# A change to a kernel

A Trainium2 kernel in raw Bass. Each change is traced through the code before it is run; then its result is given, and at the end why.

## The inputs

From the reference program:

~~~python
D_MODEL = 1024
BATCH = 1
SEQ = 256
DEPTH = 2
CHUNK = 64
HG_HEADS = 4
HG_DK = 128
HG_W = HG_HEADS * HG_DK
RET_HEADS = 4
RET_DK = 128
RET_DV = 256
RET_QK = RET_HEADS * RET_DK
RET_V = RET_HEADS * RET_DV
ML_HEADS = 4
ML_DK = 128
ML_DV = 256
ML_QK = ML_HEADS * ML_DK
ML_V = ML_HEADS * ML_DV
CONV_W = 4
D_FF = 4 * D_MODEL
EPS = 1e-6
GATE_CAP = 15.0
ROPE_BASE = 10000.0
N_EVEN = (DEPTH + 1) // 2
N_ODD = DEPTH // 2
EVEN_IN = 4 * HG_W + 2 * RET_QK + 2 * RET_V
EVEN_OUT = HG_W + RET_V
ODD_IN = 2 * ML_QK + 2 * ML_V + 2 * ML_HEADS
DEPTH_2 = 1
DN_HEADS = 4
DN_HEAD_DIM = 128
DN_WIDTH = DN_HEADS * DN_HEAD_DIM
DN_CONV = 4
DN_CHUNK = 64
MB_HEADS = 8
MB_HEAD_DIM = 64
MB_WIDTH = MB_HEADS * MB_HEAD_DIM
MB_BLOCK = 256
MB_TOPK = 3
MB_QCHUNK = 32
N_BRANCH = 2
IN_COLS = 4 * DN_WIDTH + 2 * DN_HEADS + 4 * MB_WIDTH + N_BRANCH * D_MODEL
NORM_EPS = 1e-6
_drawn_inputs = setup_inputs
def setup_inputs(seed=0):
    out = dict(first_inputs(seed))
    for name, value in second_inputs(seed + 1).items():
        if name != "x":
            out[name + "_2"] = value
    return out
def setup_inputs(seed=0):
    import zlib
    import numpy as np
    out = dict(_drawn_inputs(seed))
    spreads = {}
    factors = {'hg_lower_bound': 2.918,
     'od_conv_b': 7.428,
     'g_pre_2': 8.0,
     'g_post_2': 8.0,
     'a_log_2': 5.963,
     'dn_norm_g_2': 8.0}
    for name, (base, spread) in spreads.items():
        noise = np.random.default_rng([zlib.crc32(name.encode()), seed]).standard_normal(out[name].shape)
        drawn = base * np.exp(spread * noise) if base else spread * noise
        out[name] = jnp.asarray(drawn.astype(out[name].dtype))
    for name, factor in factors.items():
        out[name] = (out[name] * factor).astype(out[name].dtype)
    return out
~~~

## The kernel

This version passes the check below. Parts that the changes do not touch are left out, as marked.

~~~python
from contextlib import ExitStack
import numpy as np
import concourse.bass as bass
import concourse.mybir as mybir
from concourse.alu_op_type import AluOpType as ALU
F32 = mybir.dt.float32
F32R = mybir.dt.float32r
BF16 = mybir.dt.bfloat16
ACT = mybir.ActivationFunctionType
AX = mybir.AxisListType.X
P = 128
T = 256
TT = T // P
D = 1024
DC = D // P
EPS = 1e-6
H = 4
# ... lines 18 to 21 left out
SPLIT = 4
NEG = -1e30
def plan_tiles():
# ... lines 25 to 31 left out
    def rows(name, w, r0, n):
        for i in range(n // 256):
            tiles.append((name, "C", w, r0 + 256 * i, 0))
    columns = dict(hf=512, hq=0, hi=1024, hg=1536, rq=2048, rk=2560, rv0=3072, rv1=3584, rg0=4096, rg1=4608)
# ... lines 36 to 68 left out
TILES = plan_tiles()
FIRST = {}
LAST = {}
# ... lines 72 to 74 left out
    LAST[_t[0]] = _n + 1
# ... lines 76 to 88 left out
def plan_lin():
# ... lines 90 to 97 left out
            if ada_summed(l, i):
                out.append("*" + ada_summed(l, i))
        return out
# ... lines 101 to 107 stand in the diff
_LIN = plan_lin()
LIN = {name.lstrip("*"): n for n, name in enumerate(_LIN)}
SPECIAL = {name[1:]: n for n, name in enumerate([g for g in _LIN if g[0] == "*"])}
# ... lines 111 to 117 left out
def constants():
    f = np.float32
    s, t = np.arange(P)[:, None], np.arange(P)[None, :]
    ident = np.eye(P, dtype=f)
    ones = np.ones((P, P), f)
# ... lines 123 to 127 left out
    dk = 128
# ... lines 129 to 138 left out
    at, out = 0, {}
# ... lines 140 to 154 left out
NCOL = _at
ROWS = ["n0post", "n0mpost", "n1post", "n1mpost", "bgate", "gpost"]
O_AT = dict(q=0, k=1024, v=2048, og=4096, w=6144, pt=7680, rows=9216, junk=13568, pre=15616, y=0)
# ... lines 158 to 173 stand in the diff
        def sb(name, shape, dt=F32):
            return ctx.enter_context(nc.sbuf_tensor(name, shape, dt))
        def sem(name):
            return ctx.enter_context(nc.semaphore(name))
# ... lines 178 to 182 left out
        h_hi = sb("h_hi", [P, 12, T], F32R)
        h_lo = sb("h_lo", [P, 12, T], F32R)
# ... lines 185 to 191 left out
        stat = sb("stat", [P, 160])
        ada_col = sb("ada_col", [P, 16])
        gat = sb("gat", [P, 80])
# ... lines 195 to 201 stand in the diff
            return cst[0:rows_, C_AT[name][0]:C_AT[name][1]]
        ident, ones = const_of("ident"), const_of("ones")
        def gate(name, n=8):
            return gat[:, GATE[name]:GATE[name] + n]
# ... lines 206 to 213 left out
        def own_blocks(ap, b, at=None):
            c = 64 * b if at is None else at
            return ap[64 * b:64 * b + 64, :].rearrange("p (n t) -> p n t", n=8)[:, :, c:c + 64]
        def by_tile(ap):
            return ap.rearrange("p (t h) -> p t h", t=TT)
# ... lines 219 to 232 left out
        tile_used = sem("tile_used")
        lin_special = sem("lin_special")
# ... lines 235 to 247 left out
        xx_ready = sem("xx_ready")
        ht_ready = sem("ht_ready")
# ... lines 250 to 256 stand in the diff
        gates_done = sem("gates_done")
        z_gate = sem("z_gate")
# ... lines 259 to 261 left out
        crow_done = sem("crow_done")
# ... lines 263 to 267 left out
        rows_ready = sem("rows_ready")
        conv_ready = sem("conv_ready")
        taps_ready = sem("taps_ready")
# ... lines 271 to 275 left out
        l2_done = sem("l2_done")
        erow_ready = sem("erow_ready")
# ... lines 278 to 281 left out
        p_done = sem("p_done")
        p_copied = sem("p_copied")
# ... lines 284 to 290 stand in the diff
        u_done = sem("u_done")
        v_ready = sem("v_ready")
# ... lines 293 to 317 left out
            def after(s, n=1):
                seen[s.name] = seen.get(s.name, 0) + n
                eng.wait_ge(s, seen[s.name])
            return after
        def filled(eng, name):
            if name in SPECIAL:
                eng.wait_ge(lin_special, SPECIAL[name] + 1)
            else:
                eng.wait_ge(tile_used, ORDINAL[LAST[name]])
        def pair(name):
            return lin[LIN[name] % 2]
        def freed(name):
            return lin_free[LIN[name] % 2]
        def read_out(eng, name):
            eng.wait_ge(freed(name), LIN[name] // 2 + 1)
# ... lines 333 to 360 left out
        def _(pool):
            pool.wait_ge(x_loaded[1], 16)
            pool.dma_start(msk[:, :], masks).then_inc(s_even, 16)
# ... lines 364 to 371 stand in the diff
                        pool.wait_ge(v_conv, o)
                    pool.wait_ge(s_even, 32)
# ... lines 374 to 387 left out
                pool.dma_start(rowbuf[:, :], rows[i:i + 1, :].to_broadcast([P, D])).then_inc(s_row, 16)
        @block.tensor
        def _(pe):
            after = counter(pe)
            late = []
            def open_pair(name):
                g = LIN[name]
                if g >= 2:
                    pe.wait_ge(lin_free[g % 2], g // 2)
# ... lines 397 to 399 left out
            def passes(dst, st_hi, st_lo, mv_hi, mv_lo, first, last):
                pe.matmul(dst, st_hi, mv_hi, start=first, stop=False)
                pe.matmul(dst, st_hi, mv_lo, start=False, stop=False)
                return pe.matmul(dst, st_lo, mv_hi, start=False, stop=last)
            def project_feature_major(name, halves=(0, 1)):
                if 0 in halves:
                    open_pair(name)
                for i in halves:
                    hi, lo = split_tile(FIRST[name] + i)
# ... lines 409 to 414 left out
            def project_token_major(name, halves=(0, 1), token_tiles=(0, 1)):
                if 0 in halves:
                    open_pair(name)
                for i in halves:
                    hi, lo = split_tile(FIRST[name] + i)
# ... lines 420 to 466 left out
            def transposes(names, src, first=0, to=None):
                for i, name in enumerate(names):
# ... lines 469 to 473 left out
                    mm.then_inc(lin_special, 1)
                late.extend(((first if to is None else to) + 4 * i, name) for i, name in enumerate(names))
            def norm_in(names):
                for t in range(TT):
                    after(xn_ready)
                    for i, name in enumerate(names):
# ... lines 480 to 485 left out
                        if t == TT - 1:
                            mm.then_inc(lin_special, 1)
                late.extend((4 * i, name) for i, name in enumerate(names))
            def turned(t, b, names, done, scaled=False):
# ... lines 490 to 495 left out
                for k in range(4 * b, 4 * b + 4):
                    at = LEAD["xs"] + t * D + k * P
                    src = arena[:, at:at + P] if scaled else x[:, t, k * P:(k + 1) * P]
                    mm = pe.transpose(pair(names[t])[:, k * P:(k + 1) * P], src, ident)
                mm.then_inc(xt_done, 1)
            def lead(name, names, done, scaled=False):
                def products(i, t, ks):
                    hi, lo = split_tile(FIRST[name] + i)
# ... lines 504 to 522 left out
                    turned(1, 0, names, done)
                    products(1, 0, range(4))
                    turned(1, 1, names, done)
# ... lines 526 to 535 stand in the diff
                for c in range(4):
                    for t in range(TT):
                        at = c * T + t * P
                        z = LEAD["z"] + t * 512 + c * P
                        mm = pe.transpose(pair(name)[:, at:at + P], arena[:, z:z + P], ident)
                mm.then_inc(lin_special, 1)
# ... lines 542 to 570 left out
            def ada_sum(name):
# ... lines 572 to 578 left out
                mm.then_inc(lin_special, 1)
# ... lines 580 to 664 left out
            accumulate_rows("ev_out", lambda c: chunk((c + 8) % 12), True, True, {1: last_heads},
                            first_turned(("n0c0", "n0c1"), 0))
            mlp(0, first_turned(("n1a0", "n1a1"), 1))
# ... lines 668 to 677 stand in the diff
            def gate_sums():
                after(sp_ready)
                at = GATE_ACC["sum"]
                tri = const_of("causal")[:, 0:P]
                for t in range(TT):
                    o = acc[:, at + 4 * t:at + 4 * t + 4]
                    if t == 1:
                        pe.matmul(o, ones, gate("sp")[:, 0:4], start=True, stop=False)
                    mm = pe.matmul(o, tri, gate("sp")[:, 4 * t:4 * t + 4], start=t == 0, stop=True)
                mm.then_inc(cum_done, 1)
            def turned_columns(at, src):
                for t in range(TT):
# ... lines 690 to 699 stand in the diff
                open_pair(name)
                for h in range(H):
                    sel = ident[0:H, h:h + 1].to_broadcast([H, P])
                    mm = pe.matmul(pair(name)[:, h * n:(h + 1) * n], sel, row(w, base)[:, t0:t0 + n], start=True, stop=True)
                mm.then_inc(lin_special, 1)
# ... lines 705 to 712 left out
            turned_columns(GATE_ACC["row"], stat[:, 56:64]).then_inc(crow_done, 1)
# ... lines 714 to 744 left out
            mm.then_inc(lin_special, 1)
# ... lines 746 to 756 left out
            def at(name, n=P, off=0):
                return arena[:, S_AT[name] + off:S_AT[name] + off + n]
            def srow(i):
                return row(i, S_AT["rows"])
            def fill(name, half):
                (project_feature_major if name in ("dk", "dq", "dv", "bq", "bk") else project_token_major)(name, (half,))
            def sum_squares(src):
                after(l2_sq)
                for i in range(8):
                    for b in range(2):
# ... lines 767 to 777 stand in the diff
            lead_turned("dk")
            fill("dq", 0)
# ... lines 780 to 817 stand in the diff
            fillers = [(n, i) for n in ("bk", "bv", "bz", "gd0") for i in range(2)]
            fill(*fillers[0])
# ... lines 820 to 864 left out
            mm.then_inc(lin_special, 1)
# ... lines 866 to 958 left out
        def _(act):
# ... lines 960 to 962 left out
            def link(ins):
                steps[0] += 1
                ins.then_inc(act_step, 1)
                act.wait_ge(act_step, steps[0])
            def split_until(n):
                for j in range(split_next[0], min(n, n_tiles)):
                    if is_ada(j):
                        continue
                    o = ORDINAL[j]
                    act.wait_ge(loaded[j % RAW], 16 * (j // RAW + 1))
                    if o >= SPLIT:
                        act.wait_ge(tile_used, o - SPLIT + 1)
                    act.copy(w_hi[:, o % SPLIT, :], raw[:, j % RAW, :]).then_inc(hi_done, 1)
                split_next[0] = max(split_next[0], min(n, n_tiles))
            def ahead(name):
                split_until(past(name, 3))
# ... lines 979 to 997 left out
            def boundary(name, names, gain, bias=None):
# ... lines 999 to 1008 left out
                def h_part(t, b):
                    after(xt_done)
                    for k in range(4 * b, 4 * b + 4):
                        ins = act.activation(h_hi[:, k, t * P:(t + 1) * P], pair(names[t])[:, k * P:(k + 1) * P], ACT.Identity,
                                             scale=gain(k), bias=0.0 if bias is None else bias(k))
# ... lines 1014 to 1043 left out
            def lead_out(name, t, func, scaled=True):
# ... lines 1045 to 1051 left out
                act.activation(arena[:, z:z + 512], acc[:, t * 512:(t + 1) * 512], func,
                               scale=r_of(t) if scaled else 1.0).then_inc(z_out, 1)
# ... lines 1054 to 1058 left out
            def to_h(names, gain, bias=None, dst=h_hi, first=0):
                for i, name in enumerate(names):
                    filled(act, name)
                    for c in range(4):
                        k = first + 4 * i + c
                        ins = act.activation(dst[:, k, :], pair(name)[:, c * T:(c + 1) * T], ACT.Identity,
                                             scale=gain(k), bias=0.0 if bias is None else bias(k))
# ... lines 1066 to 1125 left out
            def copy_out(name, dst, func=ACT.Copy):
                ahead(name)
                filled(act, name)
                act.activation(dst.rearrange("p (t c) -> p t c", t=TT) if len(dst.shape) == 2 else dst,
                               pair(name)[:, :].rearrange("p (t c) -> p t c", t=TT), func).then_inc(freed(name), 1)
# ... lines 1131 to 1177 left out
            def row(i, base=O_AT["rows"]):
# ... lines 1179 to 1189 left out
            def scaled_out(name, dst, func=ACT.Copy):
# ... lines 1191 to 1194 left out
                ins.then_inc(freed(name), 1)
# ... lines 1196 to 1201 left out
            act.activation(gate("z", 16), gate("z", 16), ACT.Tanh, scale=1 / 15.0).then_inc(tanh_done, 1)
            copy_out("mq", arena[:, O_AT["pre"]:O_AT["pre"] + 1024])
            after(abs_ready)
            act.activation(gate("e"), gate("mag"), ACT.Exp, scale=-1.0).then_inc(exp_ready, 1)
# ... lines 1206 to 1214 left out
            act.wait_ge(cols_read, 1)
            act.activation(stat[:, 72:80], stat[:, 64:72], ACT.Exp).then_inc(exp_ready, 1)
# ... lines 1217 to 1219 left out
            act.activation(w, w, ACT.Exp, scale=-1.0).then_inc(w_exp_ready, 1)
# ... lines 1221 to 1234 left out
            def at(name, n=1024, off=0):
                return arena[:, S_AT[name] + off:S_AT[name] + off + n]
            def srow(i):
                return row(i, S_AT["rows"])
# ... lines 1239 to 1249 left out
            act.activation(gate("e"), gate("mag"), ACT.Exp, scale=-1.0).then_inc(exp_ready, 1)
            split_until(LAST["dk"] + 4)
            conv_silu(S_AT["k"])
            act.wait_ge(silu_ready, 3)
# ... lines 1254 to 1279 stand in the diff
            act.wait_ge(v_conv, 3)
            silu(S_AT["v"])
            copy_out("bq", at("bq"))
            filled(act, "dvt")
            for i in range(8):
                ins = act.activation(at("vb", P, i * P), pair("dvt")[:, i * P:(i + 1) * P], ACT.Copy, scale=stat[:, 128 + i:129 + i])
            ins.then_inc(freed("dvt"), 1)
# ... lines 1287 to 1292 left out
            for l in range(2, 8):
                split_until(LAST["bq"] + 3 + l)
                after(p_done)
                if l < 7:
                    act.copy(at("Pm", 512), acc[:, 0:512]).then_inc(p_copied, 1)
                else:
                    act.copy(low("Pm", 1), acc[64:P, 0:512]).then_inc(p_copied, 1)
# ... lines 1300 to 1303 left out
            act.activation(at("wt", 512), acc[:, 512:1024], ACT.Copy, scale=-1.0).then_inc(wt_ready, 1)
            after(s_done)
            act.copy(at("S", 512), acc[:, 1024:1536]).then_inc(wt_ready, 1)
# ... lines 1307 to 1319 left out
            for g in range(3):
                filled(act, f"bt{g}")
                act.copy(at("pt", 1024, g * 1024), pair(f"bt{g}")[:, :]).then_inc(freed(f"bt{g}"), 1)
# ... lines 1323 to 1332 left out
        def _(dve):
# ... lines 1334 to 1336 left out
            def link(ins):
                steps[0] += 1
                ins.then_inc(dve_step, 1)
                dve.wait_ge(dve_step, steps[0])
            def split_until(n):
                for j in range(split_next[0], min(n, n_tiles)):
                    r = raw[:, j % RAW, :]
                    if is_ada(j):
                        i, part = int(TILES[j][0][3:]), TILES[j][4] // 512
                        dve.wait_ge(loaded[j % RAW], 16 * (j // RAW + 1))
                        if i >= 2 and part == 0:
                            dve.wait_ge(lin_special, SPECIAL[f"ada{i - 2}"] + 1)
                        a = ada_acc[:, i % 2, :]
                        for k in range(4):
                            w = r[:, k * 512:(k + 1) * 512]
                            ck = stat[:, 48 + 4 * part + k:49 + 4 * part + k]
                            if part == 0 and k == 0:
                                link(dve.tensor_scalar(a, w, ck, None, ALU.mult))
                            elif k < 3:
                                link(dve.scalar_tensor_tensor(a, w, ck, a, ALU.mult, ALU.add))
                            else:
                                dve.scalar_tensor_tensor(a, w, ck, a, ALU.mult, ALU.add).then_inc(tile_split, 1)
                                dve.wait_ge(tile_split, j + 1)
                        continue
                    o = ORDINAL[j]
                    dve.wait_ge(hi_done, o + 1)
                    hi = w_hi[:, o % SPLIT, :]
                    dve.tensor_tensor(w_lo[:, j % RAW, :], r, hi.bitcast(F32), ALU.subtract).then_inc(tile_split, 1)
                split_next[0] = max(split_next[0], min(n, n_tiles))
            def ahead(name):
                split_until(past(name, 3))
            def root(n, width):
                after(ss_ready)
                dve.tensor_scalar(stat[:, 16:16 + n], stat[:, 0:n], 1.0 / width, EPS, ALU.mult, ALU.add).then_inc(ms_ready, 1)
                after(sd_ready)
                link(dve.reciprocal(stat[:, 0:n], stat[:, 32:32 + n]))
            def after_squares(t):
                after(ss_ready)
                dve.tensor_scalar(stat[:, 16 + t:17 + t], stat[:, 2 * t:2 * t + 1], stat[:, 2 * t + 1:2 * t + 2], EPS * D,
                                  ALU.add, ALU.add).then_inc(ms_ready, 1)
# ... lines 1377 to 1383 left out
            def scales_in(t):
                after(ss_ready)
                tile_root(t)
                dve.tensor_scalar(arena[:, t * P:(t + 1) * P], ident, stat[:, 8 + t:9 + t], None, ALU.mult).then_inc(xn_ready, 1)
            def to_h(names, gain, bias=None, dst=(h_hi, h_lo), first=0):
                for i, name in enumerate(names):
                    for c in range(4):
# ... lines 1391 to 1393 left out
                        src = pair(name)[:, c * T:(c + 1) * T]
                        hi = dst[0][:, k, :].bitcast(F32)
                        lo = dst[1][:, k, :]
# ... lines 1397 to 1402 left out
                    ins.then_inc(freed(name), 1)
# ... lines 1404 to 1408 left out
            def updated(t):
                for c in range(2):
                    x_half = x[:, t, c * 512:(c + 1) * 512]
                    dve.scalar_tensor_tensor(x_half, gained(t, c), stat[:, 8 + t:9 + t], x_half, ALU.mult, ALU.add).then_inc(x_done, 1)
# ... lines 1413 to 1419 left out
            def boundary(name, names, gain, bias=None):
                row = rowbuf[:, :]
                def x_mean(t):
                    after(xx_ready, 2)
                    dve.tensor_scalar(stat[:, 18 + t:19 + t], stat[:, 4 + 2 * t:5 + 2 * t], stat[:, 5 + 2 * t:6 + 2 * t], EPS * D,
                                      ALU.add, ALU.add).then_inc(ms_ready, 1)
                def x_scale(t):
                    after(sd_ready)
# ... lines 1428 to 1439 stand in the diff
                    after(ht_hi)
                    ks = range(4 * b, 4 * b + 4)
                    def of(part, k):
                        return part[:, k, t * P:(t + 1) * P]
                    def src(k):
# ... lines 1445 to 1457 left out
                    ins.then_inc(ht_ready if b == 0 else freed(names[t]), 1)
# ... lines 1459 to 1498 left out
            def gate_weights(name):
                after(wg_hi_ready)
                w = col(name, 0, 64).rearrange("p (k m) -> p k m", k=DC)
                dve.tensor_tensor(wg_lo, w, wg_hi.bitcast(F32), ALU.subtract).then_inc(wg_ready, 1)
# ... lines 1503 to 1566 left out
            def keep(l):
# ... lines 1568 to 1578 left out
                src = acc[:, a:a + 512].rearrange("p (n t) -> p n t", n=8)
# ... lines 1580 to 1618 left out
            def scaled_heads(width, dst, heads, gate=None):
                for t in range(TT):
                    for h in heads:
                        i = t * H + h
                        src = acc[:, i * width:(i + 1) * width]
# ... lines 1624 to 1660 left out
            def mlp(l):
                ahead(f"up{l}_0")
                every = arena[:, LEAD["r"]:LEAD["r"] + T].rearrange("p (o t) -> p o t", o=1).to_broadcast([P, 4, T])
                for i in range(8):
# ... lines 1665 to 1671 left out
                    if i > 0:
                        filled(dve, name)
                        at = 8192 + (i % 2) * 1024
                        dve.scalar_tensor_tensor(arena[:, at:at + 1024].rearrange("p (c t) -> p c t", c=4),
                                                 pair(name)[:, :].rearrange("p (c t) -> p c t", c=4), 0.0, every,
                                                 ALU.max, ALU.mult).then_inc(freed(name), 1)
# ... lines 1678 to 1686 left out
            def ada_columns(i):
                filled(dve, f"ada{i}")
                p = pair(f"ada{i}")[:, 0:4]
                if i < 2:
                    dve.tensor_tensor(ada_col[:, 4 * i:4 * i + 4], p, col("bshift", 4 * i, 4), ALU.add).then_inc(freed(f"ada{i}"), 1)
                else:
                    j = 4 * (i - 2)
                    dst = ada_col[:, 8 + j:12 + j]
                    dve.tensor_tensor(dst, p, col("bscale", j, 4), ALU.add).then_inc(freed(f"ada{i}"), 1)
# ... lines 1696 to 1702 left out
            def row(i, base=O_AT["rows"]):
                return arena[0:H, base + i * T:base + (i + 1) * T]
            def conv(name, pre, dst, weight, chunk, taps=4):
                read_out(dve, name)
                for j in reversed(range(taps)):
                    o = taps - 1 - j
                    for b in range(4):
                        src = arena[:, pre + b * T:pre + (b + 1) * T - o]
# ... lines 1711 to 1719 left out
            def rest_of_log1p():
# ... lines 1721 to 1726 left out
                link(dve.tensor_scalar(sp, q2, 1.0 / 17, None, ALU.mult))
                for i in range(7, 0, -1):
                    link(dve.scalar_tensor_tensor(sp, sp, 1.0 / (2 * i + 1), q2, ALU.add, ALU.mult))
# ... lines 1730 to 1745 stand in the diff
            link(dve.tensor_scalar(by_tile(gate("src")), th[:, :, 4:8], -15.0, None, ALU.mult))
            magnitude()
            conv("mq", O_AT["pre"], O_AT["q"], "convw", 0)
            rest_of_log1p()
            dve.engine_nop().then_inc(sp_ready, 1)
            split_until(LAST["mq"] + 5)
            after(cum_done)
            link(dve.tensor_copy(gate("sum"), acc[:, GATE_ACC["sum"]:GATE_ACC["sum"] + 8]))
            dve.scalar_tensor_tensor(by_tile(stat[:, 56:64]), th[:, :, 0:4], 15.0, by_tile(gate("sum")), ALU.mult, ALU.add).then_inc(c_gate, 1)
# ... lines 1755 to 1758 left out
            dve.tensor_tensor(pre.rearrange("p (c t) -> p c t", c=4), pair("mk")[:, :].rearrange("p (c t) -> p c t", c=4), every,
                              ALU.mult).then_inc(freed("mk"), 1)
# ... lines 1761 to 1763 left out
            dve.tensor_tensor_scan(row(8), row(5), acc[0:H, GATE_ACC["row"]:GATE_ACC["row"] + T], 0.0, ALU.mult, ALU.max).then_inc(crow_ready, 1)
            split_until(LAST["mv0"] + 3)
            after(cols_done)
            dve.tensor_tensor(stat[:, 64:72], gate("sum"), acc[:, GATE_ACC["m"]:GATE_ACC["m"] + 8], ALU.subtract).then_inc(cols_read, 1)
            filled(dve, "mrow")
            w3 = arena[:, O_AT["w"]:O_AT["w"] + 1536].rearrange("p (h t) -> p h t", h=H)
            for h in range(H):
                src = pair("mrow")[:, h * T:(h + 1) * T]
                dve.tensor_scalar(w3[:, h, 0:T], src, stat[:, 56 + h:57 + h], 0.0, ALU.subtract, ALU.max)
                ins = dve.tensor_scalar(w3[:, h, T:T + P], src[:, P:T], stat[:, 60 + h:61 + h], 0.0, ALU.subtract, ALU.max)
            ins.then_inc(freed("mrow"), 1)
            read_out(dve, "mrow")
            dve.engine_nop().then_inc(w_diff_ready, 1)
# ... lines 1777 to 1786 left out
            dve.tensor_copy(stat[:, 80:88], pair("mden")[:, 0:8]).then_inc(freed("mden"), 1)
# ... lines 1788 to 1794 left out
            dve.tensor_scalar(stat[:, 16:24], stat[:, 16:24], 1.0 / 256, EPS, ALU.mult, ALU.add).then_inc(ms_ready, 1)
# ... lines 1796 to 1815 left out
            boundary("down1_7", ("n2a0", "n2a1"), lambda k: ada_col[:, 8 + k:9 + k], lambda k: ada_col[:, k:k + 1])
            def at(name, n=1024, off=0):
                return arena[:, S_AT[name] + off:S_AT[name] + off + n]
            def srow(i):
# ... lines 1820 to 1828 stand in the diff
            conv("dk", S_AT["pre"], S_AT["k"], "convd", 4)
            rest_of_log1p()
            ealog = gate("ealog", 4).rearrange("p (o h) -> p o h", o=1).to_broadcast([P, TT, 4])
            dve.scalar_tensor_tensor(by_tile(gate("sum")), by_tile(gate("sp")), -1.0, ealog, ALU.mult, ALU.mult).then_inc(sp_ready, 1)
            split_until(LAST["dk"] + 4)
            def over_blocks(m):
                return m.rearrange("p (o t) -> p o t", o=1).to_broadcast([P, 8, P])
            def lengths(reads):
                after(cols_done)
                dve.tensor_scalar(stat[:, 16:24], acc[:, 0:8], EPS, None, ALU.add).then_inc(cols_read, 1)
# ... lines 1839 to 1852 stand in the diff
                                        ALU.mult, ALU.add))
            g, less, whole, rest = (srow(i).rearrange("p (t a m) -> p t a m", t=TT, a=2) for i in (7, 8, 9, 2))
            def end(a):
                return g[:, :, a, 63:64].to_broadcast([H, TT, 64])
# ... lines 1857 to 1859 left out
            link(dve.tensor_tensor(whole[:, :, 1, :], g[:, :, 1, :], end(0), ALU.add))
            for a in range(2):
# ... lines 1862 to 1879 stand in the diff
                    for a in range(2):
                        c = h * T + t * P + a * 64
                        j = 96 + (a * TT + t) * H + h
                        ins = dve.tensor_scalar(at("D", 64, c), pair("drow")[:, c:c + 64], stat[:, j:j + 1], 0.0, ALU.subtract, ALU.min)
# ... lines 1884 to 1889 stand in the diff
                dve.tensor_scalar(at("kbg", P, h * P), pair("dkt")[:, i * P:(i + 1) * P], stat[:, 136 + h:137 + h], None, ALU.mult)
                ins = dve.tensor_scalar(at("ke", P, h * P), pair("dkt")[:, h * P:(h + 1) * P], stat[:, 112 + h:113 + h], None, ALU.mult)
            ins.then_inc(freed("dkt"), 1)
            read_out(dve, "dkt")
            dve.engine_nop().then_inc(kbg_ready, 1)
# ... lines 1895 to 1897 left out
            dve.tensor_tensor(at("qg", 512).rearrange("p (h t) -> p h t", h=H), q3,
                              pair("deg")[:, 0:512].rearrange("p (h t) -> p h t", h=H), ALU.mult).then_inc(freed("deg"), 1)
            read_out(dve, "deg")
            dve.engine_nop().then_inc(qg_ready, 1)
# ... lines 1902 to 1905 left out
            link(dve.tensor_tensor(at("at"), at("D"), at("beta"), ALU.mult))
            after(sc_done)
            dve.tensor_tensor(at("qk"), at("D"), acc[:, 1024:2048], ALU.mult)
            dve.tensor_tensor(at("at"), at("at"), acc[:, 0:1024], ALU.mult).then_inc(at_ready, 1)
# ... lines 1910 to 1912 left out
            dve.tensor_tensor(y8, over_blocks(ident), y8, ALU.subtract).then_inc(Y_ready, 1)
# ... lines 1914 to 1933 left out
            dve.tensor_tensor(at("grow"), pair("gate")[:, :], rowbuf[:, :], ALU.add).then_inc(freed("gate"), 1)
# ... lines 1935 to 1940 left out
            for g in range(2):
                after(bs_done)
                dve.scalar_tensor_tensor(at("s", 1536, g * 1536).rearrange("p (h t) -> p h t", h=4), sc[:, :, 0:384], 64 ** -0.5,
                                         blk, ALU.mult, ALU.add).then_inc(bs_ready, 1)
# ... lines 1945 to 1951 left out
            def gated(i, gate):
# ... lines 1953 to 1957 left out
                else:
                    own = acc[:, i * 1024:(i + 1) * 1024].rearrange("p (t c) -> p t c", t=TT)
                    link(dve.tensor_tensor(sig, own, sig, ALU.mult))
                    dve.tensor_tensor(mix, mix, sig, ALU.add).then_inc(mix_ready, 1)
# ... lines 1962 to 1987 left out
def _host_layout(i):
# ... lines 1989 to 2032 left out
    rows = np.stack([g[0, 1], g[0, 3], g[1, 1], g[1, 3], b[2 * D:], np.asarray(i["g_post_2"][0])])
# ... lines 2034 to 2046 left out
~~~

## The check

Each version is built for the chip and then run in the instruction-level simulator with its race detector on. The run must end, and the outputs must be finite and agree with the reference within bounds. A version can fail by a data race, a semaphore race, a deadlock, NaN or inf, wrong values, a read of memory that it has not written, or a refusal by the build. The simulator fills memory that was never written with NaN and refuses most reads of bytes that still belong to an earlier tile.

## Change 1, to the kernel above

~~~diff
--- before.py
+++ after.py
@@ -101,7 +101,7 @@
     g += mlp(0)
     g += ["n1a0", "n1a1", "*mq", "mk", "mv0", "mv1", "*mrow", "mo0", "*mden", "mo1", "*y1a", "*y1b"]
     g += mlp(1)
-    g += ["n2a0", "n2a1", "*dk", "dq", "dz", "*dkn", "dv", "*dqn", "*dbeta", "*drow", "*dkt", "bq",
+    g += ["n2a0", "n2a1", "*dk", "dq", "dz", "dv", "*drow", "*dbeta", "*dkt", "bq",
           "*deg", "*dvt", "bk", "bv", "bz", "gd0", "*gate", "gd1", "*dyt", "*bt0", "*bt1", "*bt2",
           "gm0", "*by", "gm1", "*byt", "*y2a", "*y2b"]
     return g
@@ -158,16 +158,16 @@
 S_AT = dict(k=0, q=1024, v=2048, bq=3072, qg=4096, vb=5120, D=6144, at=7168, X=8192, Y=9216, Pm=10240, am=11264,
             qk=13312, z=14336, rows=15360,
             pre=10240,
-            sqk=9216, sqq=8192, dia=6144, beta=8192,
+            sqk=9216, sqq=8192, beta=8192,
             kbg=4608, ke=16640, v0=8192, v1=8704, S=10240, wt=10752,
             bk=1024, bv=2048, bz=0, grow=15360, sig_gd0=7168, sig_gd1=6144,
             ydn=11264, s=8192, pt=11264, ymb=7168, mix=4096, sig_gm0=8192, sig_gm1=9216)
 ARENA = 17920
 E_AT = dict(qs=0, k=1024, b=2048, D=3072, Z0=4096, Z1=5120, scd=6144, sco=7168, vhg=7680, rq=8704, rk=9728,
             ghg=10752, rv=11776, gret=13824, swap_rq=13824, swap_rk=14848, even=15872, y=0, pt=3072, junk=4608)
-LEAD = dict(xs=8192, bias=4096, z=11264, diag=17408, r=17664)
+LEAD = dict(xs=8192, bias=4096, z=11264, r=17664)
 GATE = dict(z=0, src=16, mag=24, e=32, q=40, q2=48, sp=56, sum=64, ealog=72)
-GATE_ACC = dict(z=1536, sum=1552, m=1568, row=1664, brow=1024)
+GATE_ACC = dict(z=1536, sum=1568, m=1584, row=1664)
 SUMS = ["ev_out", "down0_7", "od_out", "down1_7", "out"]
 def build(nc, weights, cols, rows, const, const_even, masks, x_in, out, stop=None):
     with ExitStack() as ctx:
@@ -195,7 +195,8 @@
         arena = sb("arena", [P, ARENA])
         lin = [ctx.enter_context(nc.psum_tensor(f"lin{i}", [P, 1024], F32)) for i in range(2)]
         acc = ctx.enter_context(nc.psum_tensor("acc", [P, 2048], F32))
-        wg_hi, wg_lo = (h[:, 8, 0:64].rearrange("p (k m) -> p k m", k=DC) for h in (h_hi, h_lo))
+        wg = h_hi[:, 8, 0:128].rearrange("p (k a m) -> p k a m", k=DC, a=2)
+        wg_hi, wg_lo = wg[:, :, 0, :], wg[:, :, 1, :]
         def col(name, i=0, n=1, rows_=P):
             return colbuf[0:rows_, COL[name] + i:COL[name] + i + n]
         def const_of(name, rows_=P):
@@ -250,7 +251,6 @@
         lead_done = sem("lead_done")
         z_out = sem("z_out")
         r_done = sem("r_done")
-        rd_ready = sem("rd_ready")
         rb_done = sem("rb_done")
         r_ready = sem("r_ready")
         tanh_done = sem("tanh_done")
@@ -284,7 +284,8 @@
         lv_done = sem("lv_done")
         X_ready = sem("X_ready")
         Y_ready = sem("Y_ready")
-        diag_ready = sem("diag_ready")
+        length_ready = sem("length_ready")
+        norm_done = sem("norm_done")
         cols_done = sem("cols_done")
         cols_read = sem("cols_read")
         half_done = sem("half_done")
@@ -364,8 +365,8 @@
             pool.dma_start(arena[:, E_AT["even"]:E_AT["even"] + CE_W], const_even).then_inc(s_even, 16)
             for i in range({"even": 1, "mlp0": 2, "odd": 3, "mlp1": 4}.get(stop, 6)):
                 if i == 5:
-                    pool.wait_ge(taps_ready, 1)
                     for o in range(1, 4):
+                        pool.wait_ge(taps_ready, 1 + o)
                         at = S_AT["pre"] + (o - 1) * 1024
                         v, tap = (arena[:, a:a + 1024].rearrange("p (b t) -> p b t", b=4) for a in (S_AT["v"], at))
                         pool.tensor_tensor(v[:, :, o:T], v[:, :, o:T], tap[:, :, 0:T - o], ALU.add).then_inc(v_conv, 1)
@@ -526,10 +527,13 @@
                 products(1, 0, range(4, 8)).then_inc(lead_done, 1)
                 products(0, 1, range(8)).then_inc(tile_used, 1)
                 products(1, 1, range(8)).then_inc(tile_used, 1)
+            def column_as_row(out, j):
+                return pe.transpose(out, stat[:, j:j + 1].to_broadcast([P, P]), ident)
             def broadcast_r():
-                after(rd_ready)
-                pe.matmul(acc[:, 1024:1024 + T], ones, arena[:, LEAD["diag"]:LEAD["diag"] + T],
-                          start=True, stop=True).then_inc(rb_done, 1)
+                after(r_done, 2)
+                for t in range(TT):
+                    mm = column_as_row(acc[:, 1024 + t * P:1024 + (t + 1) * P], 10 + t)
+                mm.then_inc(rb_done, 1)
             def lead_turned(name):
                 after(z_out, 2)
                 open_pair(name)
@@ -668,10 +672,11 @@
             def gates():
                 after(wg_ready)
                 for t in range(TT):
-                    at = GATE_ACC["z"] + 8 * t
+                    at = GATE_ACC["z"] + 16 * t
                     for k in range(DC):
-                        h = [part[:, k, t * P:(t + 1) * P] for part in (h_hi, h_lo)]
-                        mm = passes(acc[:, at:at + 8], *h, wg_hi[:, k, :], wg_lo[:, k, :], k == 0, k == DC - 1)
+                        hi, lo = (part[:, k, t * P:(t + 1) * P] for part in (h_hi, h_lo))
+                        pe.matmul(acc[:, at:at + 16], hi, wg[:, k, :, :], start=k == 0, stop=False)
+                        mm = pe.matmul(acc[:, at:at + 8], lo, wg_hi[:, k, :], start=False, stop=k == DC - 1)
                 mm.then_inc(gates_done, 1)
             def row(i, base=O_AT["rows"]):
                 return arena[0:H, base + i * T:base + (i + 1) * T]
@@ -690,10 +695,10 @@
                     o = at + t * P
                     mm = pe.transpose(acc[0:H, o:o + P], src[:, 4 * t:4 * t + 4], ident)
                 return mm
-            def to_columns(which, base):
+            def to_columns(which, base, first=0):
                 for i, w in enumerate(which):
                     for t in range(TT):
-                        at = (i * TT + t) * H
+                        at = first + (i * TT + t) * H
                         mm = pe.transpose(acc[:, at:at + H], row(w, base)[:, t * P:(t + 1) * P], ident[0:H, 0:H])
                 mm.then_inc(cols_done, 1)
             def to_all_partitions(name, w, t0=0, n=T, base=O_AT["rows"]):
@@ -767,11 +772,22 @@
                         mm = pe.matmul(acc[64 * b:64 * b + 64, i:i + 1], at(src, 64, i * P + 64 * b), ones[:, 0:1],
                                        start=True, stop=True)
                 mm.then_inc(cols_done, 1)
-            def inverse_lengths(name):
+            def inverse_lengths():
+                after(length_ready)
+                for i in range(8):
+                    mm = column_as_row(acc[:, 1024 + i * P:1024 + (i + 1) * P], i)
+                mm.then_inc(norm_done, 1)
+            def head_transposes(name, src):
                 open_pair(name)
-                after(diag_ready)
-                for i in range(8):
-                    mm = pe.matmul(pair(name)[:, i * P:(i + 1) * P], ones, at("dia", P, i * P), start=True, stop=True)
+                for t in range(TT):
+                    for h in range(H):
+                        i = t * H + h
+                        mm = pe.transpose(pair(name)[:, i * P:(i + 1) * P], at(src, P, h * T + t * P), ident)
+                mm.then_inc(lin_special, 1)
+            def columns_as_rows(name, columns):
+                open_pair(name)
+                for i, j in enumerate(columns):
+                    mm = column_as_row(pair(name)[:, i * P:(i + 1) * P], j)
                 mm.then_inc(lin_special, 1)
             lead("dk", ("n2a0", "n2a1"), 3, True)
             gates()
@@ -780,38 +796,32 @@
             fill("dq", 1)
             sum_squares("sqk")
             after(sp_ready)
-            turned_columns(GATE_ACC["brow"], stat[:, 128:136])
             turned_columns(GATE_ACC["row"], gate("sum")).then_inc(crow_done, 1)
             fill("dz", 0)
-            inverse_lengths("dkn")
+            after(rows_ready)
+            inverse_lengths()
             fill("dz", 1)
             fill("dv", 0)
+            after(erow_ready)
+            to_columns((7, 8, 4, 3), S_AT["rows"], 512)
             after(cols_read)
             sum_squares("sqq")
+            after(cols_read)
+            columns_as_rows("drow", [96 + t * H + h for h in range(H) for t in range(TT)])
             fill("dv", 1)
-            inverse_lengths("dqn")
-            after(erow_ready)
+            after(l2_done)
+            inverse_lengths()
+            columns_as_rows("dbeta", [128 + t * H + h for h in range(H) for t in range(TT)])
+            head_transposes("dkt", "k")
             after(cols_read)
-            to_columns((7, 8, 4, 3), S_AT["rows"])
-            to_all_partitions("dbeta", 0, base=S_AT["rows"])
-            to_all_partitions("drow", 7, base=S_AT["rows"])
-            after(cols_read)
-            after(l2_done, 2)
+            after(l2_done)
             for i in range(8):
                 k = at("k", P, i * P)
                 pe.matmul(acc[:, i * P:(i + 1) * P], k, k, start=True, stop=True)
                 mm = pe.matmul(acc[:, 1024 + i * P:1024 + (i + 1) * P], k, at("q", P, i * P), start=True, stop=True)
             mm.then_inc(sc_done, 1)
-            def head_transposes(name, src):
-                open_pair(name)
-                for t in range(TT):
-                    for h in range(H):
-                        i = t * H + h
-                        mm = pe.transpose(pair(name)[:, i * P:(i + 1) * P], at(src, P, h * T + t * P), ident)
-                mm.then_inc(lin_special, 1)
-            head_transposes("dkt", "k")
             fill("bq", 0)
-            to_all_partitions("deg", 3, P, P, base=S_AT["rows"])
+            columns_as_rows("deg", [124 + h for h in range(H)])
             fill("bq", 1)
             after(silu_ready, 3)
             head_transposes("dvt", "v")
@@ -1254,26 +1264,28 @@
             act.activation(at("sqk"), at("k"), ACT.Square).then_inc(l2_sq, 1)
             copy_out("dq", at("pre", 1024, 1024))
             root_lengths()
-            after(crow_done, 2)
-            act.copy(srow(0), acc[0:H, GATE_ACC["brow"]:GATE_ACC["brow"] + T])
             split_until(LAST["dq"] + 4)
+            ahead("dz")
+            act.wait_ge(rows_ready, 1)
+            act.activation(srow(3), srow(9), ACT.Exp)
+            act.activation(srow(4), srow(2), ACT.Exp).then_inc(erow_ready, 1)
+            copy_out("dz", at("z"), ACT.Silu)
             conv_silu(S_AT["q"])
             act.wait_ge(silu_ready, 4)
             act.activation(at("sqq"), at("q"), ACT.Square).then_inc(l2_sq, 1)
-            copy_out("dz", at("z"), ACT.Silu)
-            act.wait_ge(rows_ready, 1)
-            act.activation(srow(3), srow(9), ACT.Exp)
-            act.activation(srow(4), srow(2), ACT.Exp).then_inc(erow_ready, 1)
             root_lengths()
             split_until(LAST["dz"] + 4)
             copy_out("dv", at("pre", 1024, 2048))
-            filled(act, "dbeta")
-            act.copy(at("beta"), pair("dbeta")[:, :]).then_inc(freed("dbeta"), 1)
-            for o in (0, 1, 2, 3):
+            def taps(o):
                 for b in range(4):
                     d = at("v", T, b * T) if o == 0 else at("pre", T, (o - 1) * 1024 + b * T)
                     ins = act.activation(d, at("pre", T, 2048 + b * T), ACT.Copy, scale=col("convd", (8 + b) * 4 + 3 - o))
-            ins.then_inc(taps_ready, 1)
+                ins.then_inc(taps_ready, 1)
+            taps(0)
+            filled(act, "dbeta")
+            act.copy(at("beta"), pair("dbeta")[:, :]).then_inc(freed("dbeta"), 1)
+            for o in range(1, 4):
+                taps(o)
             after(w_diff_ready)
             act.activation(at("D"), at("D"), ACT.Exp).then_inc(w_exp_ready, 1)
             split_until(LAST["dv"] + 4)
@@ -1428,12 +1440,7 @@
                     r = stat[:, 10 + t:11 + t]
                     dve.reciprocal(r, stat[:, 34 + t:35 + t]).then_inc(r_done, 1)
                     after(r_done)
-                    if bias is None:
-                        at = LEAD["diag"] + t * P
-                        ins = dve.tensor_scalar(arena[:, at:at + P], ident, r, None, ALU.mult)
-                        if t == 1:
-                            ins.then_inc(rd_ready, 1)
-                    else:
+                    if bias is not None:
                         at = LEAD["xs"] + t * D
                         dve.tensor_scalar(arena[:, at:at + D], x[:, t, :], r, None, ALU.mult).then_inc(xn_ready, 1)
                 def h_part(t, b):
@@ -1730,16 +1737,21 @@
                 link(dve.scalar_tensor_tensor(sp, sp, 1.0, q, ALU.add, ALU.mult))
                 link(dve.tensor_scalar(q2, gate("src"), 0.0, None, ALU.max))
                 link(dve.scalar_tensor_tensor(sp, sp, 2.0, q2, ALU.mult, ALU.add))
+            def add_gate_parts():
+                parts = acc[:, GATE_ACC["z"]:GATE_ACC["z"] + 32].rearrange("p (t a m) -> p t a m", t=TT, a=2)
+                z = by_tile(gate("z", 16))
+                link(dve.tensor_copy(z, parts[:, :, 1, :]))
+                link(dve.tensor_tensor(z, parts[:, :, 0, :], z, ALU.add))
             def magnitude():
                 src = gate("src")
                 dve.scalar_tensor_tensor(gate("mag"), src, -1.0, src, ALU.mult, ALU.max).then_inc(abs_ready, 1)
             link(dve.memset(row(5), 1.0))
             split_until(LAST["mq"] + 3)
             after(gates_done)
+            add_gate_parts()
             for t in range(TT):
-                at = GATE_ACC["z"] + 8 * t
-                ins = dve.scalar_tensor_tensor(gate("z", 16)[:, 8 * t:8 * t + 8], acc[:, at:at + 8], stat[:, 10 + t:11 + t],
-                                               col("gateb", 0, 8), ALU.mult, ALU.add)
+                z = gate("z", 16)[:, 8 * t:8 * t + 8]
+                ins = dve.scalar_tensor_tensor(z, z, stat[:, 10 + t:11 + t], col("gateb", 0, 8), ALU.mult, ALU.add)
             ins.then_inc(z_gate, 1)
             after(tanh_done)
             th = by_tile(gate("z", 16))
@@ -1820,9 +1832,10 @@
                 return row(i, S_AT["rows"])
             ahead("dk")
             after(gates_done)
+            add_gate_parts()
             z16 = by_tile(gate("z", 16))
             bias = col("dtb", 0, 8).rearrange("p (o h) -> p o h", o=1).to_broadcast([P, TT, 8])
-            dve.tensor_tensor(z16, by_tile(acc[:, GATE_ACC["z"]:GATE_ACC["z"] + 16]), bias, ALU.add).then_inc(z_gate, 1)
+            dve.tensor_tensor(z16, z16, bias, ALU.add).then_inc(z_gate, 1)
             dve.wait_ge(z_gate, 2)
             link(dve.tensor_copy(by_tile(gate("src")), z16[:, :, 4:8]))
             magnitude()
@@ -1839,14 +1852,10 @@
                 dve.wait_ge(cols_read, reads)
                 dve.engine_nop().then_inc(ms_ready, 1)
                 after(sd_ready)
-                link(dve.reciprocal(stat[:, 0:8], stat[:, 32:40]))
-                r8 = stat[:, 0:8].rearrange("p (n o) -> p n o", o=1).to_broadcast([P, 8, P])
-                dve.tensor_tensor(at("dia").rearrange("p (n t) -> p n t", n=8), over_blocks(ident), r8, ALU.mult).then_inc(diag_ready, 1)
-            def normalised(name, dst, scale):
-                filled(dve, name)
-                dve.scalar_tensor_tensor(at(dst), at(dst), scale, pair(name)[:, :], ALU.mult, ALU.mult).then_inc(freed(name), 1)
-                read_out(dve, name)
-                dve.engine_nop().then_inc(l2_done, 1)
+                dve.reciprocal(stat[:, 0:8], stat[:, 32:40]).then_inc(length_ready, 1)
+            def normalised(dst, scale):
+                after(norm_done)
+                dve.scalar_tensor_tensor(at(dst), at(dst), scale, acc[:, 1024:2048], ALU.mult, ALU.mult).then_inc(l2_done, 1)
             lengths(2)
             after(crow_done)
             link(dve.tensor_tensor_scan(srow(7), const_of("reset", H), acc[0:H, GATE_ACC["row"]:GATE_ACC["row"] + T], 0.0,
@@ -1862,18 +1871,15 @@
                 ins = dve.tensor_tensor(rest[:, :, a, :], end(1), less[:, :, a, :], ALU.subtract)
             ins.then_inc(rows_ready, 1)
             ahead("dq")
+            split_until(LAST["dq"] + 4)
             conv("dq", S_AT["pre"] + 1024, S_AT["q"], "convd", 0)
-            normalised("dkn", "k", 1.0)
-            split_until(LAST["dq"] + 4)
             ahead("dz")
-            lengths(3)
-            split_until(LAST["dz"] + 4)
-            ahead("dv")
+            normalised("k", 1.0)
             after(cols_done)
-            dve.tensor_copy(stat[:, 96:128], acc[:, 0:32]).then_inc(cols_read, 1)
-            dve.wait_ge(cols_read, 4)
+            dve.tensor_copy(stat[:, 96:128], acc[:, 512:544]).then_inc(cols_read, 1)
+            dve.wait_ge(cols_read, 3)
             link(dve.tensor_tensor(stat[:, 136:140], stat[:, 124:128], stat[:, 132:136], ALU.mult))
-            normalised("dqn", "q", 128 ** -0.5)
+            lengths(4)
             filled(dve, "drow")
             for h in range(H):
                 for t in range(TT):
@@ -1884,6 +1890,9 @@
             ins.then_inc(freed("drow"), 1)
             read_out(dve, "drow")
             dve.engine_nop().then_inc(w_diff_ready, 1)
+            split_until(LAST["dz"] + 4)
+            normalised("q", 128 ** -0.5)
+            ahead("dv")
             filled(dve, "dkt")
             for h in range(H):
                 i = H + h
~~~

### Trace

1. Hunks in diff order.
 - `plan_lin`: "*dkn" and "*dqn" go; the order is now dk, dq, dz, dv, drow, dbeta, dkt, bq, deg.
 - `S_AT`/`LEAD`/`GATE_ACC`: `dia`, `diag` and `brow` go; `sum` moves to 1568 and `m` to 1584.
 - `wg_hi`/`wg_lo` are interleaved in `h_hi[:, 8, 0:128]`.
 - Semaphores: `rd_ready` and `diag_ready` go; `length_ready` and `norm_done` are new.
 - Pool: `taps_ready` is waited per tap.
 - PE: `column_as_row`, `broadcast_r`, `gates` 16 columns wide, `to_columns` with `first`, `inverse_lengths` into acc[1024:2048], `columns_as_rows`, and a new order.
 - ACT: exponentials and dz move ahead of the q convolution; taps are split around dbeta.
 - DVE: no diagonals, `add_gate_parts`, `normalised` from acc, a new order.

2. `column_as_row`. Is a stepless column a legal operand with the right result? The input is in[p, j] = r[p], and `out = in.T @ identity` gives out[j, t] = r[t] on every partition, as ones × diag(r) did. The kernel already feeds `sel`, a `to_broadcast` view, to a matmul. The output is fp32 in PSUM, 128 columns, inside one bank. Legal and equal in value.

3. `broadcast_r` waits `after(r_done, 2)`. DVE issues `dve.reciprocal(r, ...).then_inc(r_done, 1)` for t=0 and 1 in each boundary, so PE waits at 2, 4, 6 for the boundaries into mlp(0), the odd block and mlp(1). The biased boundary is the last and uses `xs`. The call sites and `tile_root` are left out; nothing printed shows another increment. The columns read are 10 and 11, those written.

4. Gates. For t=0 the target is 1536..1551, for t=1 1552..1567, all in bank 3. Trip k=0: hi × [wg_hi, wg_lo] with start writes 16 columns; lo × wg_hi adds to the first 8. Trips k=1 to 7 add on. Does t=1's start spoil t=0? It clears the bank's bits but not its data (the Trainium skill, "PSUM — Partial Sum Buffer"), and t=0's sum is complete. Columns 8..15 never receive `stop=True`; that page says `last_mm` has no observable effect on hardware. `sum` at 1568..1575, `m` at 1584..1591 and `row` at 1664..1919 stay disjoint.

5. `add_gate_parts` copies parts a=1 to SBUF, links, then adds a=0. Each instruction has one PSUM input. Sum = hi·wg_hi + lo·wg_hi + hi·wg_lo, the earlier three passes. Odd scaling by r and the bias follow after the link.

6. `wg_lo` now lands in h_hi chunk 8, columns 8..15 of each 16. `gate_weights` waits `wg_hi_ready`, so DVE follows ACT's write, which is into the same chunk and token tile. ACT's own wait is left out, but `ev_out`'s reads of chunk 8 cover columns 0..127 as one stationary tile. PE's wait is `wg_ready`.

7. Lin order. The specials in PE order are dk, drow, dbeta, dkt, deg, dvt, the same as the list. Pairs alternate: drow reuses dz's pair, dbeta dv's, dkt drow's, bq dbeta's. drow opens between dv's halves in the other pair, so dv stays intact.

8. Column indices. `to_columns((7,8,4,3), ..., 512)` puts row i, tile t, head h at 512+(2i+t)*4+h, copied to stat 96 on. drow reads 96+4t+h: row 7. deg reads 124+h: i=3, t=1, row 3's second half, matching the old `to_all_partitions("deg", 3, P, P)`. dbeta reads 128+4t+h in h,t order, matching `beta`'s layout; those columns were already read by PE behind `sp_ready` in the old code.

9. `cols_read`/`cols_done`. DVE: lengths(2) makes 2, the copy of acc[512:544] makes 3, lengths(4) makes 4; the absolute waits 2, 3, 4 agree. PE sends `cols_done` for sqk, to_columns, sqq, in DVE's order. PE has three `after(cols_read)`, as before; with one taken in the odd block (left out) they mean 2, 3, 4: before sqq, before drow reads stat 96.., before scores. That one earlier wait is an inference.

10. acc[1024:2048]. First use: `after(rows_ready)` follows DVE's scan of row 1664.. in bank 3, and gate reads precede `sp_ready`. `norm_done` lets DVE read; `l2_done`=1 is awaited before the second write; `l2_done`=2 before the scores. stat[0:8] is overwritten by lengths(4) only after DVE passed the first `norm_done`. sqq writes bank 0 while DVE may read bank 1: separate banks.

11. Could the new order deadlock? PE dz0 needs tiles split by `LAST["dk"] + 4`, done earlier. PE then needs rows_ready and length_ready; DVE needs crow_done and ACT's first `root_lengths`, which precedes ACT's rows_ready wait. ACT sends erow_ready, then needs dz1, which PE issues before waiting erow_ready. dv0 and dv1 are split by `LAST["dq"] + 4` on both engines; dv1's high copy needs only dq used.

12. Continuing: conv dq, then ACT silu and sqq; PE sqq needs cols_read 2; DVE copy needs to_columns only; lengths(4) needs sqq and ACT's root. drow needs cols_read 3 and dz freed. PE dv1, l2_done 1, length_ready 2, then dbeta after ACT's `copy_out("dv")`. ACT's taps(0) and dbeta wait on nothing later. DVE frees drow before dkt opens. `past` is left out; read as three tiles beyond LAST, `ahead("dz")` needs dz0 used only. No cycle.

13. Taps. Pool's waits 2, 3, 4 match taps(0) plus taps(o), each incrementing once. taps(3) scales 12288.. in place, after taps(1) and taps(2) read it. Pool at o=1 touches v and 10240.., which ACT no longer writes. Beta's copy to 8192 follows PE's sqq reads, since dbeta is issued after them.

14. dkt moves before the scores: k is normalised before `l2_done` 1, which PE awaited. D at 6144 no longer shares with `dia`.

15. Weighing: no printed line yields a race, cycle or wrong index. The riskiest new access is PE's read of stat 96..103 for drow, closed by the second `after(cols_read)` at 3, given one odd-block wait. The forecast is a pass, with doubt resting on the left-out counters.

Verdict before the run: it passes the check (chance of passing: 77 in 100).

### Result

The version failed with a data race.

~~~text
RaceCondition: Single-core race (core 0)
READ(arena) without proper synchronization with prior op WRITE(arena) which is Activation instruction #389, but this READ is only synchronized with Activation instructions through #385.
Prior Instruction I-7191 : ACT Activation wait:S[tile_used]>=114 out=[dt.float32@arena_set+12288:[[17920, 128], [1, 1024]]] in=[dt.float32@lin0_set:[[1024, 128], [1, 1024]], 0, 1, 0] func=ActivationFunctionType.Copy  update:S[lin_free0]++1
Current Instruction I-7192 : ACT Activation out=[dt.float32@arena_set+2048:[[17920, 128], [1, 256]]] in=[dt.float32@arena_set+12288:[[17920, 128], [1, 256]], 0, dt.float32@colbuf_set+133:[[318, 128], [1, 1]], 0] func=ActivationFunctionType.Copy 
~~~

## Trying a fix

The message names two ScalarE instructions. Prior I-7191, Activation #389, is `copy_out("dv", at("pre", 1024, 2048))`: S_AT["pre"] 10240 + 2048 gives arena 12288..13311, and it increments lin_free0. Current I-7192 is `taps(0)` with b = 0: it reads 256 columns at 12288, writes v at 2048, and is synchronised only through #385. Before the change, `filled(act, "dbeta")` stood between them. PE fills dbeta only after `open_pair` has waited for dv's pair to be freed, so that wait also covered the copy. The change put `taps(0)` before it. A repair has to make ScalarE wait for the copy's own completion. `read_out(act, "dv")` does so and keeps `taps(0)` ahead of dbeta. The later taps sit behind dbeta's wait. DVE's normalised q, which lost its `read_out`, is likely covered through `l2_done` 2 and deg.

~~~diff
--- before.py
+++ after.py
@@ -1277,4 +1277,5 @@
             split_until(LAST["dz"] + 4)
             copy_out("dv", at("pre", 1024, 2048))
+            read_out(act, "dv")
             def taps(o):
                 for b in range(4):
~~~

The wait is for `freed("dv")` at `LIN["dv"] // 2 + 1`, which is the count after the copy's own increment, so `taps(0)` reads completed bytes. It depends on no later instruction and adds no cycle; the pair's next increment, dbeta's copy, follows it on ScalarE. No count or space changes. The remaining doubt is a second fault beyond this point, in the reordered DVE and PE work whose neighbouring lines are left out. Chance of passing: 85 in 100.

The patched version passed the check.

The run confirms that `read_out(act, "dv")` closes the race and that the check finds no second fault; the patched version was not run on a chip. The patch cures the fault: `taps(0)` still stands ahead of dbeta, and the rest of the change stands. That `l2_done` and deg cover the normalised q rests on left-out lines, as the try's "likely" says. The printed lines show no other place to mend.

## Why change 1 failed

The deciding rule is that program order on ScalarE or VectorE does not order a read after a write. It comes from the message and from the Trainium skill ("VectorE: DVE Perf Modes"). Before the change, dbeta's slot wait on PE, passed on to ACT by `lin_special`, protected these lines. The page measured stale tails on VectorE, and on ScalarE only for an accumulator output used as the next scale. Here harm on a chip is unclear.

The trace in hindsight. Step 13 went wrong. It checked `taps` against Pool's waits, the in-place third tap and the beta copy, but never asked who writes 12288 before `taps(0)` reads it. Step 12 noted that "ACT's taps(0) and dbeta wait on nothing later" and used it only against a deadlock.

The diff showed the loss: `filled(act, "dbeta")` stood before `for o in (0, 1, 2, 3):`, and in the new text it follows `taps(0)`. Step 7 had already listed how the pairs alternate and that "dbeta dv's" is the reuse, and this holds. The kernel's `link`, which makes ACT or DVE wait for its own last instruction, pointed the same way.

Step 15's claim that no printed line yields a race is false, and its riskiest access, the read of stat 96 to 103, was not the fault. The patched version leaves that read as it was and passes.

To carry over. When a change moves an instruction above a wait on its own engine, list the earlier accesses that the wait covered, including the engine's own writes and those covered through another engine's slot wait. For each moved read or write that conflicts with one of them on the same bytes, find another wait that still orders it, or add one.
